# A change to a kernel

A Trainium2 kernel in raw Bass. Each change is traced through the code before it is run; then its result is given, and at the end why.

## The inputs

From the reference program:

~~~python
D_MODEL = 1024
BATCH = 1
SEQ = 256
DEPTH = 1
CONV_DIM = 512
CONV_WIDTH = 31
GLA_HEADS = 4
GLA_DK = 128
GLA_DV = 256
GLA_LOWRANK = 16
GLA_TAU = 16.0
GLA_CHUNK = 64
QK_DIM = GLA_HEADS * GLA_DK
V_DIM = GLA_HEADS * GLA_DV
N_BRANCH = 2
N_GROUPS = 4
EXPERTS_PER_GROUP = 8
N_EXPERTS = N_GROUPS * EXPERTS_PER_GROUP
TOP_K = 2
D_EXPERT = 512
EPS = 1e-6
N_MOD = 6
IN_SIZES = (2 * CONV_DIM, QK_DIM, QK_DIM, V_DIM, V_DIM, GLA_LOWRANK, N_BRANCH * D_MODEL)
IN_DIM = 2 * CONV_DIM + 2 * QK_DIM + 2 * V_DIM + GLA_LOWRANK + N_BRANCH * D_MODEL
DEPTH_2 = 2
D_MIX = D_MODEL
HEAD_DIM = 64
RWKV_WIDTH = D_MIX // 2
RWKV_HEADS = RWKV_WIDTH // HEAD_DIM
MOBA_WIDTH = D_MIX - RWKV_WIDTH
MOBA_HEADS = MOBA_WIDTH // HEAD_DIM
DECAY_LORA = 64
ICLR_LORA = 64
GATE_LORA = 128
RWKV_PROJ = 3 * RWKV_WIDTH + DECAY_LORA + ICLR_LORA + GATE_LORA
MOBA_PROJ = 3 * MOBA_WIDTH
D_PROJ = RWKV_PROJ + MOBA_PROJ
LNX_EPS = 64e-5
MOBA_BLOCK = 256
MOBA_TOPK = 3
MOBA_Q_CHUNK = 16
MEM_LEN = 256
def setup_inputs(seed=0):
    out = dict(first_inputs(seed))
    for name, value in second_inputs(seed + 1).items():
        if name != "x":
            out[name + "_2"] = value
    return out
def setup_inputs(seed=0):
    import zlib
    import numpy as np
    out = dict(_drawn_inputs(seed))
    spreads = {}
    factors = {'g_norm1': 3.083,
     'b_dw': 6.805,
     'g_conv_ln': 5.958,
     'b_conv_ln': 8.0,
     'b_conv_pw': 8.0,
     'b_a2': 8.0,
     'g_gla_norm': 5.902,
     'b_router_g': 8.0,
     'b_router_e': 8.0,
     'final_norm_g_2': 2.861,
     'ffn1_norm_g_2': 4.603,
     'mix_norm_g_2': 3.033,
     'rwkv_a0_2': 3.18,
     'rwkv_k_k_2': 4.798,
     'rwkv_k_a_2': 3.936,
     'rwkv_ln_g_2': 5.639,
     'rwkv_ln_b_2': 6.058,
     'xattn_norm_g_2': 8.0,
     'mem_norm_g_2': 8.0,
     'ffn2_norm_g_2': 5.871}
    for name, (base, spread) in spreads.items():
        noise = np.random.default_rng([zlib.crc32(name.encode()), seed]).standard_normal(out[name].shape)
        drawn = base * np.exp(spread * noise) if base else spread * noise
        out[name] = jnp.asarray(drawn.astype(out[name].dtype))
    for name, factor in factors.items():
        out[name] = (out[name] * factor).astype(out[name].dtype)
    return out
~~~

## The kernel

This version passes the check below. Parts that the changes do not touch are left out, as marked.

~~~python
import concourse.bass as bass
from concourse import mybir
import itertools
from contextlib import ExitStack
import numpy as np
F32 = mybir.dt.float32
ALU = mybir.AluOpType
ACT = mybir.ActivationFunctionType
AX = mybir.AxisListType
P = 128
SEQ = 256
D = 1024
KD = D // P
# ... lines 14 to 19 left out
GH, GDK, GDV, LOWRANK, TAU = 4, 128, 256, 16, 16.0
NG, EPG, NE, DE = 4, 8, 32, 512
DEPTH_2 = 2
W = 512
HD = 64
NH = 8
RB = 32
XH, XHD = 4, 256
D_FF = 2816
LNX_EPS = 64e-5
# ... lines 30 to 36 left out
HEADS = 11
# ... lines 38 to 41 left out
C_LEV = 1
C_LEVT = 7
C_LOWER = 8
# ... lines 45 to 70 left out
NDIST = 3 * P
# ... lines 72 to 111 left out
def build(nc, a, out):
    ctx = ExitStack()
    with ctx:
        def sem(name):
            return ctx.enter_context(nc.semaphore(name))
        def sb(name, shape, where=None):
            return (where or ctx).enter_context(nc.sbuf_tensor(name, [P] + shape, F32))
        bank = [ctx.enter_context(nc.psum_tensor(f"bank{n}", [P, 512], F32)) for n in range(8)]
        x = sb("x", [NT, D])
        xT = sb("xT", [KD, SEQ])
        xs = sb("xs", [NT, D])
# ... lines 123 to 128 stand in the diff
        eye = K[:, EYE, :]
        ones = K[:, ONES, :]
# ... lines 131 to 151 left out
        def flat(t):
            return t.rearrange("p a b -> p (a b)")
# ... lines 154 to 161 left out
            def sync(self, back=0):
                self.eng.wait_ge(self.s, self.base + self.n - back)
# ... lines 164 to 269 left out
        AT = sb("AT", [3, GH * P], mix)
# ... lines 271 to 317 left out
        proj_act = sem("proj_act")
        proj_dve = sem("proj_dve")
# ... lines 320 to 378 left out
        BY_DVE = [0, 1, 6, 7, 9, 10]
        BY_ACT = [g for g in range(G_N) if g not in BY_DVE]
# ... lines 381 to 396 left out
        pT = sb("pT", [14, SEQ], mix2)
        lw = sb("lw", [4, SEQ], mix2)
        cw = sb("cw", [4, SEQ], mix2)
        aT = sb("aT", [4, SEQ], mix2)
        kk = sb("kk", [4, SEQ], mix2)
        R2 = sb("R2", [4, P], mix2)
        KK2 = sb("KK2", [4, P], mix2)
        bon = sb("bon", [4, SEQ], mix2)
        gT = sb("gT", [4, SEQ], mix2)
        vt = sb("vt", [NT, W], mix2)
# ... lines 407 to 413 left out
        gm = sb("gm", [KD, SEQ], moba)
# ... lines 415 to 420 left out
        mats = ExitStack()
# ... lines 422 to 427 left out
        Lt = xs[:, 0, :].rearrange("p (c n) -> p c n", c=2)
        Loff = xs[:, 1, :].rearrange("p (c n) -> p c n", c=2)
        X = pT[:, 8:12, :].rearrange("p (c a) t -> p c (a t)", c=2)
# ... lines 431 to 436 left out
        U = lw[:, :, :].rearrange("p a b -> p (a b)").rearrange("p (c n) -> p c n", c=2)
# ... lines 438 to 440 left out
        kx = sb("kx", [KD, SEQ], xat)
# ... lines 442 to 449 left out
        bias_dram = nc.dram_tensor("bias_by_distance", (NH, P, NDIST), F32)
        up_full = {s: sem(f"up_full{s}") for s in (1, 3)}
        mem_loaded = sem("mem_loaded")
# ... lines 453 to 458 left out
        bias_loaded = sem("bias_loaded")
# ... lines 460 to 462 left out
        lora_act = sem("lora_act")
        heads_psum = sem("heads_psum")
        hid_g = sem("hid_g")
        kk_sq = sem("kk_sq")
        kk_ss = sem("kk_ss")
        kk_rs = sem("kk_rs")
# ... lines 469 to 471 left out
        fac_ready = sem("fac_ready")
# ... lines 473 to 477 left out
        at_t = sem("at_t")
# ... lines 479 to 481 left out
        mat_full = sem("mat_full")
        mat_dve = sem("mat_dve")
        mat_act = sem("mat_act")
        inv_init = sem("inv_init")
# ... lines 486 to 493 left out
        yy_psum = sem("yy_psum")
# ... lines 495 to 501 stand in the diff
        bonus_ready = sem("bonus_ready")
        ycat = sem("ycat")
        gm_ready = sem("gm_ready")
        kv_psum = sem("kv_psum")
        kv_act = sem("kv_act")
        k_stored = sem("k_stored")
        v_stored = sem("v_stored")
        kv_loaded = sem("kv_loaded")
# ... lines 510 to 531 left out
        def sync1(sp):
# ... lines 533 to 559 left out
            def expert_piece(e2, p):
# ... lines 561 to 564 left out
                else:
                    src = a["w2"][0, e2 + e].rearrange("(p k) n -> p k n", p=P)
                    sp.dma_start(down_rows(p), src[:, 2 * half:2 * half + 2, :]).then_inc(moe_full[p // 2], 16)
# ... lines 568 to 573 left out
            with sp.Fori(0, PAIRS - 1) as i:
                for p in range(PIECES):
                    if p % 2 == 0 and p < 8:
                        sp.wait_ge(hid_up, i * 4 + (p // 2 + 1))
                    elif p % 2 == 0:
# ... lines 579 to 588 stand in the diff
                st(nc.gpsimd.memset(one_each[32 * q:32 * q + 1, :], 1.0))
# ... lines 590 to 626 left out
        def tensor1(pe):
# ... lines 628 to 700 left out
            def level(l):
# ... lines 702 to 704 left out
                else:
                    pe.wait_ge(proj_dve, 4)
# ... lines 707 to 712 left out
                else:
                    for h in range(GH):
                        last = nc.tensor.matmul(bank[6][:, h * P:(h + 1) * P], k[:, h, 0:P], q[:, h, P:SEQ],
# ... lines 716 to 722 stand in the diff
                if l > 0:
# ... lines 724 to 901 left out
        def vector1(dve):
# ... lines 903 to 918 left out
            def ada_take(i):
                dve.wait_ge(ada_psum, i + 1)
                if i == 3:
                    nc.vector.tensor_copy(mcol[:, 0:2, :].rearrange("p a k -> p (a k)"),
                                          bank[5][:, 0:2 * KD]).then_inc(ada_taken, 1)
                elif 6 <= i < 10:
                    hs = slice((i % 2) * 64, (i % 2) * 64 + 64)
                    nc.vector.tensor_copy(mcol[hs, (i - 2) // 2, :], bank[5][hs, 0:KD]).then_inc(ada_taken, 1)
                else:
                    n = {4: 0, 5: 1, 10: 2, 11: 3}.get(i, i - 8)
                    r = rows[:, n // 2, (n % 2) * 512:(n % 2 + 1) * 512]
                    dve.wait_ge(rows_loaded, ROWS)
                    nc.vector.tensor_tensor(r, bank[5][:, :], r, ALU.add).then_inc(ada_taken, 1)
# ... lines 932 to 950 left out
            def convolve(n):
                for tap in itertools.islice(taps, n):
                    for k in range(4):
                        src = zpad[:, k, tap:tap + SEQ]
                        if tap == 0:
                            st(nc.vector.tensor_scalar(cz[:, k, :], src, wd[:, k, 0:1],
                                                       column(cols, C1, "b_dw")[:, k:k + 1], ALU.mult, ALU.add))
                            continue
                        st.sync(back=3)
                        ins = nc.vector.scalar_tensor_tensor(out=cz[:, k, :], in0=src, scalar=wd[:, k, tap:tap + 1],
                                                             in1=cz[:, k, :], op0=ALU.mult, op1=ALU.add)
                        if tap == CONV_WIDTH - 1 and k == 3:
                            ins.then_inc(conv_ready, 1)
                        else:
                            st(ins)
# ... lines 966 to 969 left out
            dve.wait_ge(pool_steps, FILLED)
            for p in range(2):
                dve.wait_ge(proj_full, G_A + p + 1)
                dve.wait_ge(proj_act, p + 1)
# ... lines 974 to 989 stand in the diff
                for c in range(2):
                    h = 2 * p + c
                    last = nc.vector.tensor_scalar(dec[:, h, :], bank[(G_DEC + p) % NB][:, c * SEQ:(c + 1) * SEQ],
# ... lines 993 to 1000 stand in the diff
            st.sync()
            for h in range(GH):
                st(nc.vector.tensor_tensor_scan(cum[:, h, :], ones256[:, :], dec[:, h, :], 0.0, ALU.mult, ALU.add))
# ... lines 1004 to 1508 left out
        MP, MP_DVE, MP_ACT = 13, 11, 2
        N_HEADS, N_LORA = 8, 8
        N_AT = NH + XH
        KAPPA = float(np.exp(-0.5))
        FB = NGRP
        MATS = [("KK", 0, "B", 0), ("B", 0, "KK", 0), ("KK", 1, "B", 1), ("B", 1, "KK", 1),
# ... lines 1515 to 1524 stand in the diff
            return t[:, 4 * e:4 * e + 4, :]
# ... lines 1526 to 1529 left out
        def heads4(t):
            return t.rearrange("p (h t) -> p h t", t=P)
        def sync2(sp):
            def load(s, src, k, n):
                sp.dma_start(slot_w(s, k, n), src).then_inc(w_full[s], 16)
# ... lines 1535 to 1615 left out
        def pool2(pool):
# ... lines 1617 to 1620 left out
            for l in range(DEPTH_2):
# ... lines 1622 to 1626 left out
                nc.gpsimd.tensor_tensor(gm[:, :, :], memT[:, :, :],
                                        column(lc, C2, "mem_g").unsqueeze(2).to_broadcast([P, KD, SEQ]),
                                        ALU.mult).then_inc(gm_ready, 1)
                norm_rstd(pool, l * 4 + 5)
                pool.wait_ge(kv_act, l * 8 + 4)
                pool.sem_inc(pool_passed, 1)
                pool.dma_start(k_dram.ap(), flat(k_out[:, :, :])).then_inc(k_stored, 16)
                pool.wait_ge(kv_act, l * 8 + 8)
                pool.sem_inc(pool_passed, 1)
# ... lines 1636 to 1642 stand in the diff
                norm_rstd(pool, l * 4 + 6)
# ... lines 1644 to 1656 left out
        def tensor2(pe):
# ... lines 1658 to 1705 left out
            def project(l, m):
# ... lines 1707 to 1721 left out
                else:
                    t = m - 11
                    for part in range(2):
                        s = wait_piece2(pe, J_MIX + 5 + part, l)
                        w = slot_w(s, KD, 512)[:, :, 256:512] if part == 0 else slot_w(s, KD, 256)
                        for k in range(KD):
                            last = nc.tensor.matmul(b[:, part * 256:(part + 1) * 256], xT[:, k, t * P:(t + 1) * P],
                                                    w[:, k, :], start=(k == 0), stop=(k == KD - 1))
# ... lines 1730 to 1741 stand in the diff
                        ms_ = slice(m * P, (m + 1) * P)
                        if kind == 0:
                            last = nc.tensor.matmul(o, lora[0:64, ms_], pT[0:64, 12, :], start=True, stop=True)
                        elif kind == 1:
                            last = nc.tensor.matmul(o, lora[64:P, ms_], pT[64:P, 12, :], start=True, stop=True)
# ... lines 1747 to 1785 stand in the diff
                    if h >= 2:
# ... lines 1787 to 1791 left out
                def turned(h):
                    pe.wait_ge(at_p, l * N_AT + (h + 1))
                    if h >= 2:
                        pe.wait_ge(at_tc, l * N_AT + (h - 1))
# ... lines 1796 to 1798 left out
                    last.then_inc(at_t, 1)
                def values(h):
                    pe.wait_ge(at_tc, l * N_AT + (h + 1))
                    r = slice((h % 2) * 64, (h % 2) * 64 + 64)
                    o = bank[2 + h // 4][r, ((h // 2) % 2) * SEQ:((h // 2) % 2 + 1) * SEQ]
                    hs = slice(h * 64, (h + 1) * 64)
# ... lines 1805 to 1857 stand in the diff
                    for h in range(NH):
                        for r in (low, high):
                            last = nc.tensor.matmul(b[r, hcols(h)], lhs[r, ch, hcols(h)], rhs[r, ch, hcols(h)],
                                                    start=True, stop=True)
                    return last
                for n in range(1, 6):
                    q = l * N_INV + 2 * (n - 1)
                    for ch in range(2):
                        if n == 1:
                            pe.wait_ge(inv_init, l * 2 + ch + 1)
# ... lines 1868 to 1874 stand in the diff
                            pe.wait_ge(inv_ys, q - 2 + ch + 1)
                        blockwise(bank[2 * ch], Y, Pm, ch).then_inc(inv_x, 1)
                        blockwise(bank[2 * ch + 1], Pm, Y, ch).then_inc(inv_y, 1)
                vs = [slice((2 * (h % 4) + h // 4) * HD, (2 * (h % 4) + h // 4 + 1) * HD) for h in range(NH)]
                first, cross_, second = slice(0, P), slice(P, 2 * P), slice(2 * P, 3 * P)
                for ch in range(2):
                    pe.wait_ge(inv_xs, l * N_INV + 8 + ch + 1)
                    for h in range(NH):
# ... lines 1883 to 1889 stand in the diff
                                            start=True, stop=True)
# ... lines 1891 to 1964 left out
            def group_norm(l):
                for n in range(2):
                    pe.wait_ge(yy_taken, l * 2 + n + 1)
                    nc.tensor.matmul(bank[n][:, :], K[:, HEADS, :], flat(xT[:, 2 * n:2 * n + 2, :]),
                                     start=True, stop=True).then_inc(heads_psum, 1)
                mixer_out(l, 0, (4, 5, 6, 7))
                for n in range(2):
                    pe.wait_ge(gn_sq, l * 2 + (n + 1))
# ... lines 1973 to 1979 stand in the diff
                raw_transposes(pe, l * 4 + 6)
# ... lines 1981 to 2029 left out
            for l in range(DEPTH_2):
                raw_transposes(pe, l * 4 + 4)
                ffn(l, 0)
                raw_transposes(pe, l * 4 + 5)
# ... lines 2034 to 2041 stand in the diff
                raw_transposes(pe, l * 4 + 7)
                ffn(l, 1)
        def scalar2(act, st):
# ... lines 2045 to 2061 left out
            def mixer(l):
# ... lines 2063 to 2065 left out
                for k in range(4):
                    st(nc.scalar.activation(kk[:, k, :], pT[:, 4 + k, :], ACT.Copy,
                                            scale=column(lc, C2, "k_k")[:, k:k + 1]))
                st.sync()
                nc.scalar.activation(flat(cw[:, :, :]), flat(kk[:, :, :]), ACT.Square).then_inc(kk_sq, 1)
                act.wait_ge(shifted, l * 7 + 7)
                nc.scalar.activation(pT[0:64, 12, :], pT[0:64, 12, :], ACT.Tanh).then_inc(lo_ready, 1)
                nc.scalar.activation(pT[:, 13, :], pT[:, 13, :], ACT.Sigmoid).then_inc(lo_ready, 1)
                for m in range(11, 13):
# ... lines 2075 to 2084 stand in the diff
                    if kind < 2:
                        for c in range(2):
                            m = 2 * pair + c
                            last = nc.scalar.activation((lw, aT)[kind][:, m, :], bank[g][:, c * SEQ:(c + 1) * SEQ],
                                                        ACT.Sigmoid,
                                                        bias=column(lc, C2, ("w0", "a0")[kind])[:, m:m + 1])
                    else:
                        last = nc.scalar.activation(flat(gT[:, 2 * pair:2 * pair + 2, :]), bank[g][:, :], ACT.Copy)
# ... lines 2093 to 2099 stand in the diff
                nc.scalar.activation(E1, E1, ACT.Exp, scale=-KAPPA).then_inc(e_ready, 1)
                nc.scalar.activation(flat(lw[:, :, :]), flat(lw[:, :, :]), ACT.Exp, scale=-KAPPA).then_inc(e_ready, 1)
                nc.scalar.activation(small[:, 0:4], small[:, 0:4], ACT.Exp, scale=-KAPPA).then_inc(e_ready, 1)
                def expo(h):
                    act.wait_ge(at_max, l * N_AT + (h + 1))
                    o = 4 * (h % 2)
                    nc.scalar.activation(sm[:, h % 2, 0:P], sm[:, h % 2, 0:P], ACT.Exp,
                                         bias=small[:, 8 + o:9 + o], accum_out=small[:, 16 + o:17 + o])
                    nc.scalar.activation(sm[:, h % 2, P:384], sm[:, h % 2, P:384], ACT.Exp,
                                         bias=small[:, 9 + o:10 + o],
                                         accum_out=small[:, 17 + o:18 + o]).then_inc(at_e, 1)
                def take_kv(g):
                    act.wait_ge(kv_psum, l * 8 + (g + 1))
                    dst = flat(k_out[:, 2 * g:2 * g + 2, :]) if g < 4 else v_out[:, g % 2, (g // 2 - 2) * 512:
                                                                                 (g // 2 - 1) * 512]
                    nc.scalar.activation(dst, bank[g % 2][:, :], ACT.Copy).then_inc(kv_act, 1)
# ... lines 2116 to 2119 left out
                for h in range(NH):
                    if h + 1 < NH:
                        expo(h + 1)
                    act.wait_ge(at_t, l * N_AT + (h + 1))
# ... lines 2124 to 2141 stand in the diff
                low = slice(0, HD)
# ... lines 2143 to 2152 left out
                for n in range(2):
                    act.wait_ge(yy_psum, l * 2 + n + 1)
                    nc.scalar.activation(flat(xT[:, 2 * n:2 * n + 2, :]), bank[n][:, :], ACT.Copy).then_inc(yy_taken, 1)
                for n in range(2):
                    act.wait_ge(gn_xc, l * 2 + (n + 1))
# ... lines 2158 to 2166 stand in the diff
                                                scale=column(lc, C2, "ln_g")[:, k:k + 1],
                                                bias=column(lc, C2, "ln_b")[:, k:k + 1])
                    if k % 2:
                        last.then_inc(gn_aff, 1)
            def cross(l):
                gained_by_act(act, l * 4 + 6, column(lc, C2, "xattn_g"))
                for g in range(4):
                    act.wait_ge(xq_psum, l * 4 + (g + 1))
                    nc.scalar.activation(flat(qx[:, 2 * g:2 * g + 2, :]), bank[g][:, :], ACT.Copy,
                                         scale=XHD ** -0.5).then_inc(xq_act, 1)
# ... lines 2177 to 2209 left out
        def vector2(dve, st):
# ... lines 2211 to 2257 left out
            def mixer(l):
# ... lines 2259 to 2306 left out
                nc.vector.tensor_tensor(flat(lw[:, :, :]), E1, flat(lw[:, :, :]), ALU.subtract).then_inc(dec2_ready, 1)
# ... lines 2308 to 2314 left out
                for m in range(4):
                    last = nc.vector.scalar_tensor_tensor(out=cw[:, m, :], in0=pT[:, m, :],
                                                          scalar=column(lc, C2, "r_k")[:, m:m + 1],
# ... lines 2318 to 2325 stand in the diff
                st.sync()
# ... lines 2327 to 2337 left out
                def logits(h):
                    dve.wait_ge(at_s, l * N_AT + (h + 1))
                    b = bank[4 + h % 2]
                    o = 8 + 4 * (h % 2)
                    st(nc.vector.tensor_tensor(sm[:, h % 2, 0:P], b[:, 0:P], biasT[:, h, P:SEQ], ALU.add))
                    nc.vector.tensor_tensor(sm[:, h % 2, P:384], b[:, P:384], biasT[:, h, :],
                                            ALU.add).then_inc(mb_sb, 1)
                    dve.wait_ge(mb_sb, l * NH + (h + 1))
                    nc.vector.tensor_reduce(small[:, o:o + 1], sm[:, h % 2, 0:P], AX.X, ALU.max, negate=True)
                    nc.vector.tensor_reduce(small[:, o + 1:o + 2], sm[:, h % 2, P:384], AX.X, ALU.max,
                                            negate=True).then_inc(at_max, 1)
                def probs(h):
                    dve.wait_ge(at_e, l * N_AT + (h + 1))
                    o = 16 + 4 * (h % 2)
                    st(nc.vector.reciprocal(small[:, o + 2:o + 4], small[:, o:o + 2]))
                    st.sync()
                    st(nc.vector.tensor_scalar(sm[:, h % 2, 0:P], sm[:, h % 2, 0:P], small[:, o + 2:o + 3], None,
# ... lines 2355 to 2382 stand in the diff
                                                       ALU.mult)
                    if mask == C_LOWER:
                        r = slice(HD, P)
                        last = nc.vector.tensor_copy(eight(Loff, ch)[r, 4 * e:4 * e + 4, :], src[r, :, 0:HD])
                    last.then_inc(mat_dve, 1)
                def masked(idx):
# ... lines 2389 to 2410 stand in the diff
                        dve.wait_ge(inv_p, q + ch + 1)
                        nc.vector.tensor_tensor(eight(Pm, ch),
                                                bank[2 * ch][:, :].rearrange("p (h t) -> p h t", t=HD),
                                                blk(C_LEV + n), ALU.mult).then_inc(inv_pm, 1)
# ... lines 2415 to 2430 left out
                for n in range(2):
                    dve.wait_ge(heads_psum, l * N_HEADS + (n + 5))
                    t = flat(xT[:, 2 * n:2 * n + 2, :])
# ... lines 2434 to 2454 stand in the diff
                dve.wait_ge(rstd_ready, l * 4 + 7)
                def maxima(h):
                    dve.wait_ge(at_s, l * N_AT + (NH + h + 1))
# ... lines 2458 to 2464 left out
                def probs(h):
                    dve.wait_ge(at_e, l * N_AT + (NH + h + 1))
                    o = 4 * (h % 2)
                    st(nc.vector.reciprocal(xsm[:, 8 + o:10 + o], xsm[:, o + 2:o + 4]))
                    st.sync()
                    for t in range(NT):
                        s_ = sx[:, h % 2, t * SEQ:(t + 1) * SEQ]
                        last = nc.vector.tensor_scalar(s_, s_, xsm[:, 8 + o + t:9 + o + t], None, ALU.mult)
                    last.then_inc(at_p, 1)
# ... lines 2474 to 2528 left out
    parts = [first[n].reshape(P, KD) if n in ("sh2", "sc2", "g_norm2") else tiles(first[n]) for n in C1
             if n != "w_dw"]
# ... lines 2531 to 2568 left out
~~~

## The check

Each version is built for the chip and then run in the instruction-level simulator with its race detector on. The run must end, and the outputs must be finite and agree with the reference within bounds. A version can fail by a data race, a semaphore race, a deadlock, NaN or inf, wrong values, a read of memory that it has not written, or a refusal by the build. The simulator fills memory that was never written with NaN and refuses most reads of bytes that still belong to an earlier tile. The race detector takes semaphore waits and drains, with what follows from them, as order. Queue order serves between TensorE's matmuls and transposes, except in the row-tile case below; on another engine it does not order a compute instruction's write after an earlier compute instruction's read, whatever the distance. It also counts as data races, when nothing orders them, two engines on one PSUM bank and 32-partition quadrant, reads included; two matmuls from different row tiles of one tiling mode into one bank and quadrant; and two Pool instructions in which different Q7 cores both read or both write the same 16 partitions, the cores being counted from each operand's start partition. A wait on an engine's compute instruction covers its earlier compute instructions. Most reads of SBUF or PSUM bytes last written under another tensor's name are refused, padding included.

## Change 1, to the kernel above

~~~diff
--- before.py
+++ after.py
@@ -123,6 +123,7 @@
         ring = sb("ring", [SLOTS, SLOT])
         K = sb("K", [NCONST, P])
         neghalf = sb("neghalf", [8])
+        lnx_eps = sb("lnx_eps", [8])
         ss = sb("ss", [8])
         ms = sb("ms", [8])
         rstd = sb("rstd", [8])
@@ -495,7 +496,6 @@
         yy_taken = sem("yy_taken")
         gn_xc = sem("gn_xc")
         gn_sq = sem("gn_sq")
-        gn_var = sem("gn_var")
         gn_rs = sem("gn_rs")
         gn_norm = sem("gn_norm")
         gn_aff = sem("gn_aff")
@@ -579,10 +579,11 @@
                         sp.wait_ge(hid_down, i * 2 + ((p - 8) // 2 + 1))
                     expert_piece(i * 2 + 2, p)
         ROWS = 16 * 7
-        FILLED = 9
+        FILLED = 10
         def pool1(pool):
             st = Steps(pool, pool_steps)
             st(nc.gpsimd.memset(neghalf[:, :], -0.5))
+            st(nc.gpsimd.memset(lnx_eps[:, :], LNX_EPS))
             st(nc.gpsimd.memset(one_each[:, :], 0.0))
             st.sync()
             for q in range(4):
@@ -716,7 +717,7 @@
                                                 start=True, stop=True)
                 last.then_inc(att_psum, 1)
             after = {g: [] for g in range(G_N)}
-            for i, g in enumerate((1, 3, 5, 7, 10)):
+            for i, g in enumerate((1, 5, 6, 8, 10)):
                 after[g].append(("ada", 4 + i))
             for l in range(LEVELS):
                 after[LEVEL_AT[l]].append(("level", l))
@@ -974,16 +975,17 @@
                 nc.vector.tensor_tensor(zpad[:, 2 * p:2 * p + 2, CONV_WIDTH - 1:],
                                         bank[(G_A + p) % NB][:, :].rearrange("p (c t) -> p c t", c=2),
                                         cz[:, 2 * p:2 * p + 2, :], ALU.mult).then_inc(proj_dve, 1)
-                ada_take(4 + p)
             dve.wait_ge(proj_dve, 2)
             convolve(8)
+            ada_take(4)
             ada_sum(7)
+            ada_take(5)
             for p in range(2):
                 if p:
                     convolve(4)
                 dve.wait_ge(proj_full, G_K + p + 1)
                 nc.vector.tensor_copy(flat(kT[:, 2 * p:2 * p + 2, :]), bank[(G_K + p) % NB][:, :]).then_inc(proj_dve, 1)
-                ada_take(6 + p)
+            ada_take(6)
             ada_sum(8)
             for p in range(2):
                 dve.wait_ge(proj_full, G_DEC + p + 1)
@@ -993,8 +995,9 @@
                                                    column(cols, C1, "b_a2")[:, h:h + 1], None, ALU.add)
                 last.then_inc(proj_dve, 1)
             dve.wait_ge(proj_dve, 6)
+            ada_take(7)
+            convolve(3)
             ada_take(8)
-            convolve(3)
             dve.wait_ge(soft_ready, 1)
             st(nc.vector.scalar_tensor_tensor(out=flat(dec[:, :, :]), in0=flat(dec[:, :, :]), scalar=0.0,
                                               in1=flat(QS[:, 0, :, :]), op0=ALU.min, op1=ALU.subtract))
@@ -1515,10 +1518,15 @@
                 ("B", 0, "KK2", 0), ("K", 0, "KK2", 0), ("B", 0, "R2", 0), ("K", 0, "R2", 0),
                 ("K", 0, "KK", 0), ("K", 1, "KK", 1), ("B", 0, "R", 0), ("K", 0, "R", 0),
                 ("B", 1, "R", 1), ("K", 1, "R", 1)]
-        MAT_BANK = [0, 4, 2, 6] + [4, 6] * 5
+        MAT_BANK = [2, 3, 6, 3] + [4, 6] * 5
+        MAT_POS = [0, 2, 1, 3] + list(range(4, 14))
         N_MAT, N_MDVE, N_MACT, N_INV, N_U = 28, 20, 8, 10, 8
         def mats_by_dve(idx):
-            return 2 * idx + 2 if idx < 4 else 2 * (idx - 4) + 2
+            return 2 * MAT_POS[idx] + 2 if idx < 4 else 2 * (idx - 4) + 2
+        def mat_bank(idx, e):
+            return bank[MAT_BANK[idx] + (0 if idx in (1, 3) else e)]
+        def mat_done(l, idx, e):
+            return l * N_MAT + 2 * MAT_POS[idx] + e + 1
         def mats_by_act(idx):
             return 2 * (idx - 4) + 2
         def four(t, e):
@@ -1636,7 +1644,7 @@
                 pool.dma_start(v_dram.ap(), flat(v_out[:, :, :])).then_inc(v_stored, 16)
                 pool.wait_ge(k_stored, (l + 1) * 16)
                 pool.wait_ge(v_stored, (l + 1) * 16)
-                pool.wait_ge(ycat, l + 1)
+                pool.wait_ge(ycat, (l + 1) * 2)
                 pool.sem_inc(pool_passed, 1)
                 pool.dma_start(flat(kx[:, :, :]), k_dram.ap()).then_inc(kv_loaded, 16)
                 pool.dma_start(flat(vx[:, :, :]), v_dram.ap()).then_inc(kv_loaded, 16)
@@ -1730,12 +1738,19 @@
                 last.then_inc(proj_full, 1)
                 if m == 0:
                     spread_rstd(pe, l * 4 + 5, bank[7])
+                if m == 11:
+                    pe.wait_ge(kk_sq, l + 1)
+                    pe.wait_ge(proj_dve, l * MP_DVE + (len(BY_DVE) + 8))
+                    for n in range(2):
+                        nc.tensor.matmul(bank[6 + n][:, :], K[:, HEADS, :], flat(cw[:, 2 * n:2 * n + 2, :]),
+                                         start=True, stop=True).then_inc(heads_psum, 1)
             def rwkv_operands(l):
                 pe.wait_ge(lo_ready, l * 2 + 2)
                 pe.wait_ge(proj_dve, l * MP_DVE + (len(BY_DVE) + MP_DVE))
-                pe.wait_ge(proj_act, l * MP_ACT + (len(BY_ACT) + MP_ACT))
                 for g in range(6):
                     kind, pair = g // 2, g % 2
+                    if g in (3, 4):
+                        pe.wait_ge(proj_act, l * MP_ACT + (len(BY_ACT) + g - 2))
                     for c in range(2):
                         m = 2 * pair + c
                         o = bank[g][:, c * SEQ:(c + 1) * SEQ]
@@ -1747,39 +1762,75 @@
                         else:
                             last = nc.tensor.matmul(o, gup[:, ms_], pT[:, 13, :], start=True, stop=True)
                     last.then_inc(lora_psum, 1)
-                pe.wait_ge(kk_sq, l + 1)
-                for n in range(2):
-                    nc.tensor.matmul(bank[6 + n][:, :], K[:, HEADS, :], flat(cw[:, 2 * n:2 * n + 2, :]),
-                                     start=True, stop=True).then_inc(heads_psum, 1)
-                pe.wait_ge(lora_act, l * N_LORA + 6)
+                pe.wait_ge(kk_ss, (l + 1) * 2)
                 for t in range(NT):
                     for m in range(4):
-                        last = nc.tensor.transpose(bank[2 + t][:, m * P:(m + 1) * P],
+                        last = nc.tensor.transpose(bank[6 + t][:, m * P:(m + 1) * P],
                                                    pT[:, 8 + m, t * P:(t + 1) * P], eye)
                     last.then_inc(lora_psum, 1)
-            def cross_kv(l, g):
-                if g >= 2:
-                    pe.wait_ge(kv_act, l * 8 + (g - 1))
+            def cross_kv(l, g, parts=(0, 1)):
+                if 0 in parts:
+                    if g < 2:
+                        pe.wait_ge(lora_act, l * N_LORA + (g + 1))
+                    else:
+                        pe.wait_ge(kv_act, l * 8 + (g - 1))
                 s = wait_piece2(pe, J_KV + g // 2, l)
                 w = slot_w(s, KD, 512)
                 if g >= 4:
                     t = g % 2
-                    for k in range(KD):
-                        last = nc.tensor.matmul(bank[g % 2][:, :], gm[:, k, t * P:(t + 1) * P], w[:, k, :],
-                                                start=(k == 0), stop=(k == KD - 1))
+                    for part in parts:
+                        for k in range(4 * part, 4 * part + 4):
+                            last = nc.tensor.matmul(bank[g % 2][:, :], gm[:, k, t * P:(t + 1) * P], w[:, k, :],
+                                                    start=(k == 0), stop=(k == KD - 1))
                 else:
                     for c in range(2):
                         m = 2 * (g % 2) + c
                         for k in range(KD):
                             last = nc.tensor.matmul(bank[g % 2][:, c * SEQ:(c + 1) * SEQ], w[:, k, m * P:(m + 1) * P],
                                                     gm[:, k, :], start=(k == 0), stop=(k == KD - 1))
-                last.then_inc(kv_psum, 1)
+                if 1 in parts:
+                    last.then_inc(kv_psum, 1)
             def bonus(l):
-                pe.wait_ge(kv_act, (l + 1) * 8)
                 pe.wait_ge(rk_ready, l + 1)
                 for n in range(2):
-                    nc.tensor.matmul(bank[n][:, :], K[:, HEADS, :], flat(cw[:, 2 * n:2 * n + 2, :]),
+                    nc.tensor.matmul(bank[6 + n][:, :], K[:, HEADS, :], flat(cw[:, 2 * n:2 * n + 2, :]),
                                      start=True, stop=True).then_inc(heads_psum, 1)
+            def mats(l, idx, es=(0, 1)):
+                c0, c1 = slice(0, P), slice(P, SEQ)
+                def f(name, m, c, rows_):
+                    if name == "R2":
+                        return R2[rows_, m, :]
+                    if name == "KK2":
+                        return KK2[rows_, m, :]
+                    t = {"B": aT, "KK": kk}.get(name)
+                    if t is not None:
+                        return t[rows_, m, c]
+                    return pT[rows_, m + (4 if name == "K" else 0), c]
+                if idx == 2:
+                    pe.wait_ge(bonus_ready, l + 1)
+                elif idx in (6, 7, 8, 9):
+                    pe.wait_ge(mat_act, l * N_MACT + mats_by_act(idx - 2))
+                elif idx >= 10:
+                    pe.wait_ge(mat_dve, l * N_MDVE + mats_by_dve(idx - 2))
+                lhs, lc_, rhs, rc_ = MATS[idx]
+                if idx in (1, 3):
+                    pe.wait_ge(mat_dve, l * N_MDVE + (idx + 3 + es[0]))
+                    for e in es:
+                        rows_ = slice(e * HD, (e + 1) * HD)
+                        for m in range(4):
+                            last = nc.tensor.matmul(mat_bank(idx, e)[:, m * P:(m + 1) * P],
+                                                    f(lhs, m, (c0, c1)[lc_], rows_), f(rhs, m, (c0, c1)[rc_], rows_),
+                                                    start=True, stop=True)
+                        last.then_inc(mat_full, 1)
+                    return
+                for m in range(4):
+                    for e in range(2):
+                        rows_ = slice(e * HD, (e + 1) * HD)
+                        last = nc.tensor.matmul(mat_bank(idx, e)[:, m * P:(m + 1) * P],
+                                                f(lhs, m, (c0, c1)[lc_], rows_), f(rhs, m, (c0, c1)[rc_], rows_),
+                                                start=True, stop=True)
+                        if m == 3:
+                            last.then_inc(mat_full, 1)
             def moba_attention(l):
                 def scores(h):
                     r = slice((h % 2) * 64, (h % 2) * 64 + 64)
@@ -1805,53 +1856,36 @@
                     nc.tensor.matmul(o, vm[:, 0, hs], pmT[:, h % 2, 0:SEQ], start=True, stop=False)
                     nc.tensor.matmul(o[:, P:SEQ], vm[:, 1, hs], pmT[:, h % 2, SEQ:384],
                                      start=False, stop=True).then_inc(at_o, 1)
-                pe.wait_ge(kk_ss, (l + 1) * 2)
                 pe.wait_ge(lora_act, (l + 1) * N_LORA)
                 scores(0)
                 scores(1)
-                pe.wait_ge(gm_ready, l + 1)
-                for g in range(4):
-                    cross_kv(l, g)
+                cross_kv(l, 1)
+                bonus(l)
+                cross_kv(l, 2)
+                pe.wait_ge(fac_ready, l + 1)
+                mats(l, 0)
+                mats(l, 2)
+                cross_kv(l, 3)
+                fill = {0: [(4, 0), (4, 1)], 1: [(5, 0)], 2: [(5, 1)], 3: [(6, 0)], 4: [(6, 1)], 5: [(7, 0)], 6: [(7, 1)]}
                 for h in range(NH):
+                    if h == 0:
+                        pe.wait_ge(mat_dve, l * N_MDVE + 4)
                     turned(h)
                     if h + 2 < NH:
                         scores(h + 2)
+                    if h == 4:
+                        pe.wait_ge(mat_dve, l * N_MDVE + 8)
                     values(h)
+                    for g, part in fill.get(h, ()):
+                        cross_kv(l, g, (part,))
                     if h < 4:
-                        cross_kv(l, 4 + h)
+                        mats(l, 1 + 2 * (h // 2), (h % 2,))
             def rwkv_heads(l):
-                c0, c1 = slice(0, P), slice(P, SEQ)
                 low, high = slice(0, HD), slice(HD, P)
-                def f(name, m, c, rows_):
-                    if name == "R2":
-                        return R2[rows_, m, :]
-                    if name == "KK2":
-                        return KK2[rows_, m, :]
-                    t = {"B": aT, "KK": kk}.get(name)
-                    if t is not None:
-                        return t[rows_, m, c]
-                    return pT[rows_, m + (4 if name == "K" else 0), c]
-                def mats(idx):
-                    if idx in (6, 7, 8, 9):
-                        pe.wait_ge(mat_act, l * N_MACT + mats_by_act(idx - 2))
-                    elif idx >= 4:
-                        pe.wait_ge(mat_dve, l * N_MDVE + mats_by_dve({4: 1, 5: 3}.get(idx, idx - 2)))
-                    lhs, lc_, rhs, rc_ = MATS[idx]
-                    for m in range(4):
-                        for e in range(2):
-                            rows_ = (low, high)[e]
-                            last = nc.tensor.matmul(bank[MAT_BANK[idx] + e][:, m * P:(m + 1) * P],
-                                                    f(lhs, m, (c0, c1)[lc_], rows_), f(rhs, m, (c0, c1)[rc_], rows_),
-                                                    start=True, stop=True)
-                            if m == 3:
-                                last.then_inc(mat_full, 1)
-                pe.wait_ge(fac_ready, l + 1)
-                pe.wait_ge(k_stored, (l + 1) * 16)
-                pe.wait_ge(v_stored, (l + 1) * 16)
+                for idx in range(4, 8):
+                    mats(l, idx)
                 pe.wait_ge(mb_oc, (l + 1) * 2)
-                pe.wait_ge(bonus_ready, l + 1)
-                for idx in range(8):
-                    mats(idx)
+                pe.wait_ge(kv_act, (l + 1) * 8)
                 def hcols(h):
                     return slice(h * HD, (h + 1) * HD)
                 def blockwise(b, lhs, rhs, ch):
@@ -1868,7 +1902,7 @@
                         else:
                             pe.wait_ge(inv_xs, q - 2 + ch + 1)
                         blockwise(bank[2 * ch], Lt, X, ch).then_inc(inv_p, 1)
-                    mats(7 + n)
+                    mats(l, 7 + n)
                     for ch in range(2):
                         pe.wait_ge(inv_pm, q + ch + 1)
                         if n > 1:
@@ -1883,7 +1917,7 @@
                         last = nc.tensor.matmul(bank[2 * ch][low, hcols(h)], Loff[high, ch, hcols(h)],
                                                 X[high, ch, hcols(h)], start=True, stop=True)
                     last.then_inc(u_psum, 1)
-                mats(13)
+                mats(l, 13)
                 pe.wait_ge(mat_dve, l * N_MDVE + mats_by_dve(12))
                 for h in range(NH):
                     last = nc.tensor.matmul(bank[4][:, hcols(h)], Luk[:, h, first], vt[:, 0, vs[h]],
@@ -1973,7 +2007,7 @@
                     nc.tensor.matmul(bank[2 + n][:, :], K[:, HEADS, :], xs[:, 0, n * 512:(n + 1) * 512],
                                      start=True, stop=True).then_inc(heads_psum, 1)
                 mixer_out(l, 1, (4, 5, 6, 7))
-                pe.wait_ge(ycat, l + 1)
+                pe.wait_ge(ycat, (l + 1) * 2)
                 mixer_out(l, 0, (0, 1, 2, 3))
                 mixer_out(l, 1, (0, 1, 2, 3))
             def cross_attention(l):
@@ -2034,8 +2068,9 @@
                 for m in range(MP):
                     project(l, m)
                 rwkv_operands(l)
+                pe.wait_ge(gm_ready, l + 1)
+                cross_kv(l, 0)
                 moba_attention(l)
-                bonus(l)
                 rwkv_heads(l)
                 group_norm(l)
                 cross_attention(l)
@@ -2075,10 +2110,16 @@
                     act.wait_ge(proj_full, l * MP + (G_N + m + 1))
                     nc.scalar.activation(vm[:, m - 11, :], bank[m % 8][:, :], ACT.Copy,
                                          scale=rstd[:, m - 11:m - 10]).then_inc(proj_act, 1)
-                for n in range(2):
-                    act.wait_ge(kk_ss, l * 2 + (n + 1))
-                    t = flat(bon[:, 2 * n:2 * n + 2, :])
-                    nc.scalar.activation(t, t, ACT.Sqrt).then_inc(kk_rs, 1)
+                    if m == 12:
+                        continue
+                    for n in range(2):
+                        act.wait_ge(kk_ss, l * 2 + (n + 1))
+                        t = flat(bon[:, 2 * n:2 * n + 2, :])
+                        st(nc.scalar.activation(t, t, ACT.Ln))
+                    st.sync()
+                    for n in range(2):
+                        t = flat(bon[:, 2 * n:2 * n + 2, :])
+                        nc.scalar.activation(t, t, ACT.Exp, scale=-0.5).then_inc(kk_rs, 1)
                 for g in range(6):
                     act.wait_ge(lora_psum, l * N_LORA + (g + 1))
                     kind, pair = g // 2, g % 2
@@ -2093,7 +2134,7 @@
                     last.then_inc(lora_act, 1)
                 for t in range(NT):
                     act.wait_ge(lora_psum, l * N_LORA + (t + 7))
-                    nc.scalar.activation(vt[:, t, :], bank[2 + t][:, :], ACT.Copy).then_inc(lora_act, 1)
+                    nc.scalar.activation(vt[:, t, :], bank[6 + t][:, :], ACT.Copy).then_inc(lora_act, 1)
                 act.wait_ge(dec2_ready, l + 1)
                 nc.scalar.activation(E3, E1, ACT.Exp, scale=KAPPA).then_inc(e_ready, 1)
                 act.wait_ge(e_ready, l * 4 + 1)
@@ -2124,18 +2165,20 @@
                     if h >= 2:
                         act.wait_ge(at_o, l * N_AT + (h - 1))
                     nc.scalar.activation(pmT[:, h % 2, :], bank[6 + h % 2][:, 0:384], ACT.Copy).then_inc(at_tc, 1)
-                    if 1 <= h <= 4:
-                        take_kv(3 + h)
+                    if h % 2:
+                        take_kv(4 + h // 2)
                     if h % 4 == 3:
                         act.wait_ge(at_o, l * N_AT + (h + 1))
                         m = 4 + 2 * (h // 4)
                         nc.scalar.activation(flat(xT[:, m:m + 2, :]), bank[2 + h // 4][:, :],
                                              ACT.Copy).then_inc(mb_oc, 1)
+                act.wait_ge(k_stored, (l + 1) * 16)
+                act.wait_ge(v_stored, (l + 1) * 16)
                 for idx in range(4, 8):
                     for e in range(2):
-                        act.wait_ge(mat_full, l * N_MAT + 2 * idx + e + 1)
+                        act.wait_ge(mat_full, mat_done(l, idx, e))
                         dst = four(Noff, e) if idx == 4 else four((Luk, Mrb, Mrk)[idx - 5], e)[:, :, P:2 * P]
-                        nc.scalar.activation(dst, heads4(bank[MAT_BANK[idx] + e][:, :]), ACT.Copy).then_inc(mat_act, 1)
+                        nc.scalar.activation(dst, heads4(mat_bank(idx, e)[:, :]), ACT.Copy).then_inc(mat_act, 1)
                 def take_u(nth, dst, src, scale=1.0):
                     act.wait_ge(u_psum, l * N_U + nth)
                     nc.scalar.activation(dst, src, ACT.Copy, scale=scale).then_inc(u_taken, 1)
@@ -2158,9 +2201,13 @@
                     nc.scalar.activation(xs[:, 0, n * 512:(n + 1) * 512], flat(xT[:, 2 * n:2 * n + 2, :]),
                                          ACT.Square).then_inc(gn_sq, 1)
                 for n in range(2):
-                    act.wait_ge(gn_var, l * 2 + (n + 1))
+                    act.wait_ge(heads_psum, l * N_HEADS + (n + 7))
+                    st(nc.scalar.activation(xs[:, 1, n * 512:(n + 1) * 512], bank[2 + n][:, :], ACT.Ln,
+                                            scale=1.0 / HD, bias=lnx_eps[:, 0:1]))
+                st.sync()
+                for n in range(2):
                     t = xs[:, 1, n * 512:(n + 1) * 512]
-                    nc.scalar.activation(t, t, ACT.Sqrt).then_inc(gn_rs, 1)
+                    nc.scalar.activation(t, t, ACT.Exp, scale=-0.5).then_inc(gn_rs, 1)
                 for k in range(4):
                     act.wait_ge(gn_norm, l * 2 + (k // 2 + 1))
                     last = nc.scalar.activation(xT[:, k, :], xT[:, k, :], ACT.Identity,
@@ -2318,8 +2365,6 @@
                                                           in1=pT[:, 4 + m, :], op0=ALU.mult, op1=ALU.mult)
                 last.then_inc(rk_ready, 1)
                 dve.wait_ge(kk_rs, l * 2 + 2)
-                st(nc.vector.reciprocal(flat(bon[:, :, :]), flat(bon[:, :, :])))
-                st.sync()
                 st(nc.vector.tensor_tensor(kk[:, :, :], kk[:, :, :], bon[:, :, :], ALU.mult))
                 st.sync()
                 st(nc.vector.tensor_tensor(aT[:, :, :], kk[:, :, :], aT[:, :, :], ALU.mult))
@@ -2355,28 +2400,15 @@
                                                ALU.mult))
                     nc.vector.tensor_scalar(sm[:, h % 2, P:384], sm[:, h % 2, P:384], small[:, o + 3:o + 4], None,
                                             ALU.mult).then_inc(at_p, 1)
-                dve.wait_ge(bias_loaded, 16)
-                logits(0)
-                for h in range(NH):
-                    if h + 1 < NH:
-                        if h >= 1:
-                            dve.wait_ge(at_t, l * N_AT + h)
-                        logits(h + 1)
-                    probs(h)
-                for n in range(2):
-                    dve.wait_ge(heads_psum, l * N_HEADS + (n + 3))
-                    last = nc.vector.tensor_tensor(flat(bon[:, 2 * n:2 * n + 2, :]), bank[n][:, :],
-                                                   flat(pT[:, 8 + 2 * n:10 + 2 * n, :]), ALU.mult)
-                last.then_inc(bonus_ready, 1)
                 def blk(n):
                     return blocks[:, n, :].unsqueeze(1).to_broadcast([P, NH, HD])
                 def eight(t, ch):
                     return t[:, ch, :].rearrange("p (h t) -> p h t", t=HD)
                 def diagonal(idx, e, dst, mask):
                     ch = idx // 2
-                    src = heads4(bank[MAT_BANK[idx] + e][:, :])
+                    src = heads4(mat_bank(idx, e)[:, :])
                     d = eight(dst, ch)
-                    dve.wait_ge(mat_full, l * N_MAT + 2 * idx + e + 1)
+                    dve.wait_ge(mat_full, mat_done(l, idx, e))
                     for r, c in ((slice(0, HD), slice(0, HD)), (slice(HD, P), slice(HD, P))):
                         last = nc.vector.tensor_tensor(d[r, 4 * e:4 * e + 4, :], src[r, :, c],
                                                        blocks[r, mask, :].unsqueeze(1).to_broadcast([HD, 4, HD]),
@@ -2389,22 +2421,42 @@
                     dst, at, mask = {8: (Luk, 0, UPPER), 9: (Luk, 2, UPPER), 10: (Mrb, 0, UPPER_EQ),
                                      11: (Mrk, 0, UPPER_EQ), 12: (Mrb, 2, UPPER_EQ), 13: (Mrk, 2, UPPER_EQ)}[idx]
                     for e in range(2):
-                        dve.wait_ge(mat_full, l * N_MAT + 2 * idx + e + 1)
+                        dve.wait_ge(mat_full, mat_done(l, idx, e))
                         nc.vector.tensor_tensor(four(dst, e)[:, :, at * P:(at + 1) * P],
-                                                heads4(bank[MAT_BANK[idx] + e][:, :]),
+                                                heads4(mat_bank(idx, e)[:, :]),
                                                 K[:, mask, :].unsqueeze(1).to_broadcast([P, 4, P]),
                                                 ALU.mult).then_inc(mat_dve, 1)
-                dve.wait_ge(mem_loaded, 64)
-                for ch in range(2):
-                    for e in range(2):
-                        diagonal(2 * ch, e, Lt, C_LOWER)
-                    for e in range(2):
-                        diagonal(2 * ch + 1, e, X, C_LEV)
-                    dve.wait_ge(mat_dve, l * N_MDVE + 4 * ch + 4)
+                def inverse_start(ch):
+                    dve.wait_ge(mat_dve, l * N_MDVE + 2 * ch + 6)
                     st(nc.vector.tensor_tensor(eight(Y, ch), eight(Lt, ch), blk(C_LEVT), ALU.mult))
                     st(nc.vector.tensor_tensor(eight(X, ch), blk(C_EYE), eight(X, ch), ALU.subtract))
                     st.sync()
                     nc.vector.tensor_tensor(eight(Y, ch), blk(C_EYE), eight(Y, ch), ALU.subtract).then_inc(inv_init, 1)
+                dve.wait_ge(bias_loaded, 16)
+                dve.wait_ge(mem_loaded, 64)
+                logits(0)
+                for h in range(NH):
+                    if 1 <= h <= 4:
+                        ch, e = (h - 1) // 2, (h - 1) % 2
+                        diagonal(2 * ch + 1, e, X, C_LEV)
+                        if e == 1:
+                            inverse_start(ch)
+                    if h + 1 < NH:
+                        if h >= 1:
+                            dve.wait_ge(at_t, l * N_AT + h)
+                        logits(h + 1)
+                    probs(h)
+                    if h == 0:
+                        for n in range(2):
+                            dve.wait_ge(heads_psum, l * N_HEADS + (n + 3))
+                            last = nc.vector.tensor_tensor(flat(bon[:, 2 * n:2 * n + 2, :]), bank[6 + n][:, :],
+                                                           flat(pT[:, 8 + 2 * n:10 + 2 * n, :]), ALU.mult)
+                        last.then_inc(bonus_ready, 1)
+                        dve.wait_ge(fac_ready, l + 1)
+                        dve.wait_ge(bonus_ready, l + 1)
+                        for ch in range(2):
+                            for e in range(2):
+                                diagonal(2 * ch, e, Lt, C_LOWER)
                 for n in range(1, 6):
                     q = l * N_INV + 2 * (n - 1)
                     for ch in range(2):
@@ -2434,21 +2486,15 @@
                     nc.vector.scalar_tensor_tensor(out=t, in0=bank[n][:, :], scalar=-1.0 / HD, in1=t,
                                                    op0=ALU.mult, op1=ALU.add).then_inc(gn_xc, 1)
                 for n in range(2):
-                    dve.wait_ge(heads_psum, l * N_HEADS + (n + 7))
-                    nc.vector.tensor_scalar(xs[:, 1, n * 512:(n + 1) * 512], bank[2 + n][:, :], 1.0 / HD, LNX_EPS,
-                                            ALU.mult, ALU.add).then_inc(gn_var, 1)
-                for n in range(2):
                     dve.wait_ge(gn_rs, l * 2 + (n + 1))
                     t = flat(xT[:, 2 * n:2 * n + 2, :])
-                    st(nc.vector.reciprocal(xs[:, 1, n * 512:(n + 1) * 512], xs[:, 1, n * 512:(n + 1) * 512]))
-                    st.sync()
                     nc.vector.tensor_tensor(t, t, xs[:, 1, n * 512:(n + 1) * 512], ALU.mult).then_inc(gn_norm, 1)
                 for n in range(2):
                     dve.wait_ge(gn_aff, l * 2 + (n + 1))
-                    st(nc.vector.tensor_tensor(xT[:, 2 * n:2 * n + 2, :], xT[:, 2 * n:2 * n + 2, :],
-                                               bon[:, 2 * n:2 * n + 2, :], ALU.add))
-                st.sync()
-                nc.vector.tensor_tensor(xT[:, 0:4, :], xT[:, 0:4, :], gT[:, :, :], ALU.mult).then_inc(ycat, 1)
+                    t = xT[:, 2 * n:2 * n + 2, :]
+                    st(nc.vector.tensor_tensor(t, t, bon[:, 2 * n:2 * n + 2, :], ALU.add))
+                    st.sync()
+                    nc.vector.tensor_tensor(t, t, gT[:, 2 * n:2 * n + 2, :], ALU.mult).then_inc(ycat, 1)
                 add_tokens(4, out_psum, l * 8 + 4, l * 4 + 5)
             def cross(l):
                 gained_by_dve(dve, l * 4 + 6, column(lc, C2, "xattn_g"))
~~~

### Trace

1. Hunks, in order.
 - New SBUF tensor `lnx_eps`, 32 bytes per partition. Semaphore `gn_var` is removed.
 - A Pool memset is added and `FILLED` becomes 10.
 - First half: ada matmuls 4 to 8 now follow g = 1, 5, 6, 8, 10, and the DVE takes move with them.
 - `MAT_BANK`, `MAT_POS`, `mat_bank` and `mat_done` change the first four mats.
 - `ycat` counts 2 per layer.
 - The kk head sums move to m == 11, in banks 6 and 7. The vt transposes move to banks 6 and 7.
 - `cross_kv` takes parts. `bonus` uses banks 6 and 7. `mats` rises to `tensor2` and four mats enter the attention.
 - ACT: Ln/Exp replaces Sqrt plus reciprocal for kk and for the group norm. `take_kv` runs at odd h. The k_stored and v_stored waits move to ACT.
 - DVE: the diagonals and `inverse_start` enter the head loop.

2. `lnx_eps`: is it written before `bias=lnx_eps[:, 0:1]` is read? Pool writes it with `st(nc.gpsimd.memset(lnx_eps[:, :], LNX_EPS))` near its start. The group norm comes after `kv_act`, `k_stored` and the Pool's `rstd_ready` steps, and a wait on a later Pool instruction covers it. One new `st` and FILLED 9 to 10 agree.

3. Ada. The PE's wait for the previous take is left out, but bank 5 needs one. Ada 4 follows g=1. Take 4 follows the two A products and `convolve(8)`. Ada 5 follows g=5 and take 5 comes next. Ada 6 follows g=6, and take 6 comes after both K copies. Ada 7 follows g=8; take 7 sits after `dve.wait_ge(proj_dve, 6)`. Ada 8 follows g=10. BY_DVE pairs suggest DEC at 9 and 10, so proj_full for DEC is raised before ada 8 needs take 7. No cycle shows. The convolution's `st.sync(back=3)` still covers the step four back, and `ada_take` adds no `st` step.

4. kk sums. Do banks 6 and 7 still hold projections at m == 11? `proj_dve >= ... + 8` means m = 0 to 7 are taken, and m = 11 uses bank 3. `kk_sq` is raised by ACT work placed ahead of the m = 11 copy. ACT then waits `kk_ss` twice before its m = 12 copy. Could DVE's kk_ss sit behind `lora_act`? ACT already waited on kk_ss before its lora loop in the old order, which would have hung, so no. Ln, `st.sync()`, Exp on `bon` is ordered, and DVE waits `kk_rs` 2.

5. `rwkv_operands`. g=3 waits proj_act +1 (m=11, bank 3) and g=4 waits +2 (m=12, bank 4). Banks 0 to 2 are covered by all 11 DVE takes. The transposes wait kk_ss 2 before writing banks 6 and 7, and ACT reads `bank[6 + t]`. Consistent.

6. `cross_kv(l, 0)` uses bank 0 after lora_act 1, and g=1 uses bank 1 after lora_act 2. `moba_attention` begins with all 8 lora_act, so scores in 4 and 5, bonus in 6 and 7 and mats(0) in 2 and 3 are free. mats(2) goes to 6 and 7 after `bonus_ready`.

7. Does mats(2) make a cycle? It waits DVE's bonus product, which follows `probs(0)`, which needs at_e 1 from `expo(0)`. `take_kv(3)` needs cross_kv(3), which PE issues after mats(2). If ACT ran take_kv(3) before expo(0) this would hang. Those ACT lines are left out, so the order cannot be read; with expo(0) ahead it closes. It stays a residual risk.

8. mat counts. mat_full order is idx 0 (1,2), idx 2 (3,4), idx 1 (5,6), idx 3 (7,8). `mat_done` with MAT_POS 0,2,1,3 gives exactly these. DVE's mat_dve follows the same order. `idx + 3 + es[0]` gives 4, 5, 6, 7: each half into bank 3 waits for the reader of the previous half. This also keeps different row tiles apart in bank 3, since DVE's read lies between.

9. Head loop by hand.
 - h=0: PE waits mat_dve 4 (banks 2, 6, 7 read), turned(0), scores(2), values(0) in bank 2, cross_kv 4 (kv_act 3), then mats(1, e0). DVE at h=1 waits mat_full 5, then logits(2), probs(1).
 - h=1: ACT expo(2) needs only logits(2). take_kv(4) has kv_psum 5. PE runs part (5,0) with kv_act 4, then mats(1, e1) after mat_dve 5.
 - h=3: part (6,0) needs kv_act 5, given at ACT h=1. mats(3, e1) needs mat_dve 7.
 - h=4: `mat_dve ... + 8` precedes values(4) in bank 3. DVE does that diagonal before logits(5), needing only mat_full 8 from PE h=3.
 - h=5: (7,0) needs kv_act 6, from ACT h=3. h=6: (7,1) raises kv_psum 8, and ACT h=7 takes it. No cycle.
 Between the two parts of a g nothing else writes its bank (0 or 1), so the group's accumulation survives.

10. DVE buffers. X aliases `pT[:, 8:12, :]`, which the bonus product reads; `dve.wait_ge(bonus_ready, l + 1)` closes that write after read. Lt and Loff lie in xs; fac_ready is waited first. `inverse_start` waits mat_dve 6 or 8, so Lt and X are complete. Where Y lies is left out. The old chain put Y's write after v_stored; the new one does not, so an alias with `v_out` or a moba tensor would race. The printed lines show none.

11. After the loop mats(4) writes banks 4 and 5 with only mat_dve 4. Are logits(6) and logits(7) read? PE passed turned(7), which waits at_p 8, and probs(7) follows logits(7) on DVE. Banks 6 and 7: values(7) waited at_tc 8. mats(6) and mats(7) wait mat_act 2 and 4. Inverse banks 0 to 3 wait kv_act 8 and mb_oc 2.

12. Noff and the others may reuse k_out and v_out. ACT waits k_stored and v_stored before its first copy. DVE's masked writes follow mats(8), which waits mat_act 6, hence the same stores. Pool's stores need kv_act 8, raised earlier on ACT, so ACT's wait is no cycle.

13. Group norm. ACT reads bank 2+n after heads_psum 7 and 8 and writes xs[:, 1]. PE's Loff reads precede those matmuls in PE order. Sync, then Exp, then gn_rs. The value is (var + eps)^-0.5, as before. `ycat` is raised twice and both printed waits use `(l + 1) * 2`.

14. Names. `def mats` inside `tensor2` only shadows the ExitStack there. `c0`, `c1` and `f` leave `rwkv_heads`; use in its left-out tail cannot be seen.

15. Weighing: every printed count and bank agrees. The riskiest new access is the early X write over pT[:, 8:12], closed by the `bonus_ready` wait. The unseen place of Y and the unseen order of expo(0) against take_kv remain, the first a possible race, the second a possible hang. The forecast is a pass.

Verdict before the run: it passes the check (chance of passing: 75 in 100).

### Result

The version passed the check. It also gave the right result on a Trainium2 chip.

## Why change 1 passed

A near version failed with a data race:

~~~text
RaceCondition: Single-core race (core 0)
READ(pT) without proper synchronization with prior op WRITE(kx) that updates kv_loaded to 48, but this READ only waited on kv_loaded >= 32. The prior op is SDMA packets on SWDGE queue 0 (qPoolDynamic) engines 0,1,2,3,4,5,6,7,8,9,10,11,12,13,14,15 (#27 on engine 0).
Prior Instruction I-764 :  PL DMACopy out=[dt.float32@kx_set:[[2048, 128], [1, 2048]]] in=[dt.float32@cross_keys_set:[[2048, 128], [1, 2048]]] queue=qPoolDynamic mode=Copy oob_is_err=True cce_op=AluOpType.bypass single_packet=False ant_dge_precooked=False  update:S[kv_loaded]+=16
[cut]
~~~

From that version to this one:

~~~diff
--- before.py
+++ after.py
@@ -1645,5 +1645,5 @@
                 pool.wait_ge(k_stored, (l + 1) * 16)
                 pool.wait_ge(v_stored, (l + 1) * 16)
-                pool.wait_ge(ycat, l + 1)
+                pool.wait_ge(ycat, (l + 1) * 2)
                 pool.sem_inc(pool_passed, 1)
                 pool.dma_start(flat(kx[:, :, :]), k_dram.ap()).then_inc(kv_loaded, 16)
~~~

Splitting the group norm's tail most easily breaks the count of `ycat`. Each trip of the last DVE loop now multiplies two slabs of `xT` by `gT` and ends in `.then_inc(ycat, 1)`, so a layer raises `ycat` by 2. The Pool queue then overwrites `kx` and `vx` by DMA. What keeps this right is `pool.wait_ge(ycat, (l + 1) * 2)` ahead of `pool.dma_start(flat(kx[:, :, :]), k_dram.ap())`.

The near version waited for `l + 1`. In layer 0 that is met after the first half, and in layer 1 the value 2 is already there from layer 0. The load of `kx` for layer 1 could then start early. The message shows it: a read of `pT` that had waited only for `kv_loaded` 32, layer 0's two loads, against the `kx` write that brings it to 48, the first load of layer 1. The rule is the message's: a write to those bytes must be ordered with the read. That `kx` and `pT` share memory is likely, since their allocation scopes are not all printed.

The other printed reader, `pe.wait_ge(ycat, (l + 1) * 2)`, has the same count. The chip run, also right, is separate evidence.

The trace in hindsight. The forecast was right. Step 13 decided it: `ycat` is "raised twice and both printed waits use `(l + 1) * 2`". It did not name the `kx` load over `pT` that this protects; step 15 put the early `X` write first as the riskiest access instead.

One clause is false: step 11 says that `mats(4)` writes "with only mat_dve 4". For index 4 `mats` has no wait of its own, and by then the PE has passed `pe.wait_ge(mat_dve, l * N_MDVE + 8)` at `h == 4`. The step's conclusion stands, since it rests on `turned(7)` and `values(7)`. Steps 8 and 9 recount correctly: `mat_done` gives 1 to 8 in PE order, and `idx + 3 + es[0]` gives 4, 5, 6, 7.

Steps 3, 7, 10 and 14 rested on left-out lines: the ada wait on the PE, the order of `expo(0)` against `take_kv(3)`, the place of `Y`, and the tail of `rwkv_heads`. The pass settles for the simulator that none of these fails.

To carry over. When a final step is split so that it increments a semaphore twice a layer, recount every wait on it, above all one that guards a DMA into memory an earlier tensor may share.
